# A change to a kernel

A Trainium2 kernel in Tile for eight cores. Each change is traced through the code before it is run; then its result is given, and at the end why.

## The inputs

From the reference program:

~~~python
D_MODEL = 2048
BATCH = 1
SEQ = 256
DEPTH = 2
CHUNK = 64
RET_HEADS = 8
RET_HEAD_DIM = D_MODEL // 16
RET_WIDTH = RET_HEADS * RET_HEAD_DIM
LRU_WIDTH = D_MODEL // 2
LRU_GROUPS = 16
LRU_GROUP_DIM = LRU_WIDTH // LRU_GROUPS
CONV_W = 4
LRU_C = 8.0
MIX_WIDTH = RET_WIDTH + LRU_WIDTH
IN_WIDTH = 4 * RET_WIDTH + 2 * LRU_WIDTH
D_FF = ((8 * D_MODEL // 3 + 255) // 256) * 256
ROPE_BASE = 10000.0
EPS = 1e-6
kernel_name = "hybrid_retention_rglru_swiglu"
_drawn_inputs = setup_float32
def setup_float32(seed: int = 0) -> dict:
    key = jax.random.key(0)
    ks = jax.random.split(key, 20)
    f32 = jnp.float32
    def nrm(k, shape, scale):
        return jax.random.normal(k, shape, f32) * scale
    def gain(k, shape):
        return 1.0 + 0.02 * jax.random.normal(k, shape, f32)
    u = jax.random.uniform(ks[13], (DEPTH, LRU_WIDTH), f32, 0.9, 0.999)
    a0 = u ** (1.0 / LRU_C)
    lam = jnp.log(a0) - jnp.log1p(-a0)
    return {
        "x": nrm(ks[0], (BATCH, SEQ, D_MODEL), 1.0),
        "norm1_g": gain(ks[1], (DEPTH, D_MODEL)),
        "w_in": nrm(ks[2], (DEPTH, D_MODEL, IN_WIDTH), D_MODEL ** -0.5),
        "ret_gn_g": gain(ks[3], (DEPTH, RET_WIDTH)),
        "lru_conv_w": nrm(ks[4], (DEPTH, CONV_W, LRU_WIDTH), CONV_W ** -0.5),
        "lru_conv_b": nrm(ks[5], (DEPTH, LRU_WIDTH), 0.01),
        "lru_wa": nrm(ks[6], (DEPTH, LRU_GROUPS, LRU_GROUP_DIM, LRU_GROUP_DIM), LRU_GROUP_DIM ** -0.5),
        "lru_ba": nrm(ks[7], (DEPTH, LRU_WIDTH), 0.01),
        "lru_wx": nrm(ks[8], (DEPTH, LRU_GROUPS, LRU_GROUP_DIM, LRU_GROUP_DIM), LRU_GROUP_DIM ** -0.5),
        "lru_bx": nrm(ks[9], (DEPTH, LRU_WIDTH), 0.01),
        "lru_lambda": lam,
        "lru_norm_g": gain(ks[10], (DEPTH, LRU_WIDTH)),
        "w_out": nrm(ks[11], (DEPTH, MIX_WIDTH, D_MODEL), MIX_WIDTH ** -0.5),
        "norm2_g": gain(ks[12], (DEPTH, D_MODEL)),
        "ffn_w_gate": nrm(ks[14], (DEPTH, D_MODEL, D_FF), D_MODEL ** -0.5),
        "ffn_w_up": nrm(ks[15], (DEPTH, D_MODEL, D_FF), D_MODEL ** -0.5),
        "ffn_w_down": nrm(ks[16], (DEPTH, D_FF, D_MODEL), D_FF ** -0.5),
        "final_g": gain(ks[17], (D_MODEL,)),
    }
def setup_float32(seed=0):
    import zlib
    import numpy as np
    out = dict(_drawn_inputs(seed))
    spreads = {}
    factors = {'ret_gn_g': 5.821,
     'lru_ba': 21.531,
     'lru_bx': 8.0,
     'lru_norm_g': 3.199,
     'norm2_g': 3.268,
     'final_g': 7.986}
    for name, (base, spread) in spreads.items():
        noise = np.random.default_rng([zlib.crc32(name.encode()), seed]).standard_normal(out[name].shape)
        drawn = base * np.exp(spread * noise) if base else spread * noise
        out[name] = __import__('jax').numpy.asarray(drawn.astype(out[name].dtype))
    for name, factor in factors.items():
        out[name] = (out[name] * factor).astype(out[name].dtype)
    return out
def setup_inputs():
    return {k: jnp.asarray(v).astype(jnp.bfloat16) for k, v in setup_float32(0).items()}
~~~

## The kernel

This version passes the check below. Parts that the changes do not touch are left out, as marked.

~~~python
import numpy as np
import concourse.bass as bass
from concourse import mybir
BF = mybir.dt.bfloat16
F32 = mybir.dt.float32
ALU = mybir.AluOpType
ACTF = mybir.ActivationFunctionType
EIGHT = ("core_a", "core_b", "hbm")
EPS = 1e-6
T, TH, D, NS = 256, 128, 2048, 16
FF = 704
def input_shard_spec():
    last2 = (None, EIGHT)
    return {
        "w_out": (None, None, EIGHT),
        "ffn_w_gate": (None, None, EIGHT),
        "ffn_w_up": (None, None, EIGHT),
        "ffn_w_down": (None, None, EIGHT),
        "ret_gn_g": last2,
        "lru_conv_w": (None, None, EIGHT),
        "lru_conv_b": last2,
        "lru_wa": (None, EIGHT, None, None),
# ... lines 23 to 42 left out
        same = (c // 64) == (a // 64)
# ... lines 44 to 47 left out
class Eng:
    def __init__(self, eng, key, order):
        self._e, self._k, self._o = eng, key, order
    def __getattr__(self, nm):
        f = getattr(self._e, nm)
        if nm in ("partition_id", "snap", "dma_start"):
            return f
        def call(*a, **k):
            self._o.op(self._k, nm, a, k)
            return f(*a, **k)
        return call
class Order:
    LAT = {"V": 0.127, "A": 0.14, "G": 0.1, "P": 0.2}
    def __init__(self, warm):
        self.now = 0.0
        self.at = {}
        self.chains = []
        self.warm = warm
        self.queue = []
        self.head = 0
        self.busy = 1.0
        self.landed = {}
        self.free = {"V": 0.0, "A": 0.0, "G": 0.0, "P": 0.0}
        self.ready = {}
        self.step = 0.0
    @staticmethod
    def cost(key, nm, out, aps, a, k):
        n = int(np.prod(out.shape[1:]))
        psum = any("ps" == x.tensor.name[:2] for x in aps)
        if key == "P":
            return n * 0.000521 * (4 if nm == "matmul" and aps[-1].dtype == F32 else 2 if aps[-1].dtype == F32 else 1)
        if nm == "bn_aggr" or nm == "memset":
            return 0.07
        if nm in ("bn_stats", "tensor_reduce", "tensor_tensor_scan"):
            n = int(np.prod(aps[1].shape[1:])) * (2 if nm == "tensor_tensor_scan" else 1)
        if key == "V":
            ptr = sum(hasattr(x, "tensor") for x in a[2:4]) if nm == "tensor_scalar" else 0
            if nm == "tensor_scalar" and not psum and ptr < 2:
                n /= 2
            return 0.069 + n / 960 + 0.06 * ptr * (n > 1)
        if key == "A":
            return (0.052 if psum else 0.094) + n / 1200 + 0.08 * sum(hasattr(k.get(x), "tensor") for x in ("bias", "scale"))
        return 0.1 + n * 0.0022 if n > 1 else 0.505
    def op(self, key, nm, a, k):
        aps = [x for x in (*a, *k.values()) if hasattr(x, "tensor")]
        if not aps:
            return
        out = aps[0]
        t = max([self.free[key]] + [self.ready.get(x.tensor.name, 0.0) for x in aps[1:]])
        if key == "P":
            t = max(t, self.now)
        e = t + self.cost(key, nm, out, aps, a, k)
        self.free[key] = e
        if key == "P":
            self.now = e
        outs = [out] + ([k["accum_out"]] if "accum_out" in k else [])
        for o in outs:
            self.ready[o.tensor.name] = e + self.LAT[key]
        self.step = max(self.step, e + self.LAT[key])
    def _next(self, busy, i):
        return max(busy, self.queue[i][0] + 1.2) + self.queue[i][1]
    def dma_to(self, t):
        while self.head < len(self.queue) and max(self.busy, self.queue[self.head][0] + 1.2) < t:
            self.busy = self._next(self.busy, self.head)
            self.landed[self.head] = self.busy + 1.75
            self.head += 1
    def sent(self, src, dst, dur):
        t = max(self.free["G"], self.ready.get(src.tensor.name, self.now)) + 0.45
        self.free["G"] = t
        self.dma_to(t + 1.2)
        self.busy = max(self.busy, t) + dur
        self.ready[dst.tensor.name] = self.busy + 0.35
        return self.busy + 0.35
    def arrival(self, i):
        self.dma_to(self.now)
        b = self.busy
        for k in range(self.head, i + 1):
            b = self._next(b, k)
            self.landed[k] = b + 1.75
        return self.landed[i]
    def until_landed(self, i):
        while self.arrival(i) > self.now:
            t = min([self.arrival(i)] + [self._wake(c) for c in self.chains])
            self.idle(t)
            self.due()
    def fire(self, ev, dt=0.0):
        self.at[ev] = self.step
    def fire_at(self, ev, t):
        self.at[ev] = t
    def spawn(self, gen, dt=0.0):
        self.chains.append([self.now + dt, gen, self.now + dt])
    def _wake(self, c):
        return max(c[2], self.at.get(c[0], 1e9)) if isinstance(c[0], str) else c[0]
    def due(self):
        while True:
            ready = [c for c in self.chains if self._wake(c) <= self.now]
            if not ready:
                return
            c = min(ready, key=self._wake)
            try:
                w = self._wake(c)
# ... lines 149 to 151 left out
                if isinstance(y, tuple):
                    c[0] = max(w, self.free[y[0]] - 0.15)
                else:
                    c[0] = y if isinstance(y, str) else self.step if y is None else max(w, self.now) + y
            except StopIteration:
                self.chains.remove(c)
    def until(self, ev):
        self.due()
        while self.at.get(ev, 1e9) > self.now:
            t = min([self.at.get(ev, 1e9)] + [self._wake(c) for c in self.chains])
            assert t < 1e8, ev
            self.idle(t)
            self.due()
    def idle(self, t):
        while t - self.now > 0.45 and self.now > 14:
            self.warm(max(1, min(8, int((t - self.now - 0.2) / 0.07))))
        self.now = max(t, self.now)
    def run(self, gen):
        for _ in gen:
            self.due()
    def drain(self):
        while self.chains:
            self.idle(max(self.now, min(self._wake(c) for c in self.chains)))
            self.due()
def kernel(tc, ins, outs):
    nc = tc.nc
    SP = nc.sync
    sch = Order(None)
    V, A, G, PE = (Eng(e, k, sch) for e, k in ((nc.vector, "V"), (nc.scalar, "A"), (nc.gpsimd, "G"), (nc.tensor, "P")))
# ... lines 181 to 186 left out
    AX = mybir.AxisListType
    I32 = mybir.dt.int32
    def bc(ap, n):
        return ap.unsqueeze(1).to_broadcast([ap.shape[0], n, ap.shape[1]])
    def bcl(ap, n):
        return ap.unsqueeze(2).to_broadcast([ap.shape[0], ap.shape[1], n])
    with (
# ... lines 194 to 196 left out
        tc.sbuf_pool(name="work", bufs=1) as sp,
        tc.psum_pool(name="ps", bufs=3) as pp,
        tc.psum_pool(name="pc", bufs=3) as pcp,
        tc.psum_pool(name="pw", bufs=2) as pwp,
    ):
        def psum(shape, dt=F32, pool=pp):
            t = pool.tile([128, 512], F32, name="ps")
            n = int(np.prod(shape[1:]))
            ap = t[:]
            if dt != F32:
                ap = ap.bitcast(dt)
            ap = ap[: shape[0], :n]
            if len(shape) == 3:
                ap = ap.rearrange("p (a b) -> p a b", a=shape[1])
            return ap
        def cpsum(shape, dt=F32):
            return psum(shape, dt, pcp)
        def work(shape, dt, name, bufs=None):
            return sp.tile(shape, dt, name=name, **({"bufs": bufs} if bufs else {}))
        xbuf = [[xp.tile([128, 8, 128 + 2 * c], BF, name=f"xbuf{h}_{c}") for c in range(2)] for h in range(2)]
        rbuf = [xp.tile([128, 8, TH], BF, name=f"rbuf{h}") for h in range(2)]
        lbuf = [xp.tile([128, 8, 130], BF, name=f"lbuf{h}") for h in range(2)]
        pbuf = [xp.tile([128, 8, TH], BF, name=f"pbuf{h}") for h in range(2)]
        hbuf = [[xp.tile([128, 8, (256, 256, 128)[g]], BF, name=f"hbuf{h}_{g}") for g in range(3)] for h in range(2)]
        qbuf = [xp.tile([128, 4, TH], BF, name=f"qbuf{h}") for h in range(2)]
        fbuf = xp.tile([128, 8, 2], BF, name="fbuf")
        psend = [xp.tile([128, 8, TH], BF, name=f"psend{h}") for h in range(2)]
        xt = [xp.tile([128, D], BF, name=f"xt{h}")[:] for h in range(2)]
        ots = [hbuf[0][0], hbuf[0][1]]
        win = [wp.tile([128, NS, 256], BF, name=f"win{j}") for j in range(3)]
        wout = wp.tile([128, NS, 256], BF, name="wout")
        ta = wp.tile([128, NS, 768], BF, name="wgu_a")
        tu = wp.tile([128, NS, 256], BF, name="wgu_u")
        tg = wp.tile([128, NS, 384], BF, name="wgu_g")
        FOFF = [0, 128, 320, 448, 576]
        wdn = [wp.tile([128, D], BF, name=f"wdn{k}") for k in range(5)]
        wdq = wp.tile([128, 4, 256], BF, name="wdq")
# ... lines 234 to 236 left out
        SYNC = mybir.DependencyInfo(mybir.DependencyClass.Sync, mybir.DependencyReason.DATA)
        stream = []
        keys = {}
        def load(out_ap, in_ap, key=None, first=True, more=False):
            i = SP.dma_start(out=out_ap, in_=in_ap)
            n = 2 * int(np.prod(out_ap.shape)) * (1 if out_ap.dtype == BF else 2)
            depth = 4 if n < 240000 or len(stream) < 14 else 3
            if len(stream) >= depth and first:
                tc.add_manual_dep(i.ins, stream[-depth].name, SYNC, reason="pace")
            if not more:
                stream.append(i.ins)
            keys[key] = len(sch.queue)
            sch.queue.append([sch.now, n / 331e3])
        shared = [t[:] for t in (*xbuf[0], *xbuf[1], *rbuf, *lbuf, *pbuf, *hbuf[0], *hbuf[1], *qbuf, fbuf)]
        with tc.collective(replica_groups=[list(range(8))], shared_outs=shared, sems=46) as cc:
            sem_it = iter(cc.sems)
            def send(dst, src):
                sem = next(sem_it)
                inc = cc.remote_dma_broadcast_einops(dst, src, remote_sem=sem, repeat="R p f -> S p R f")
                cc.wait_inc(sem, inc, acquire=[dst])
                return sch.sent(src, dst, 8 * 2 * int(np.prod(src.shape)) / 360e3)
            def send_half(dst, src):
                sem = next(sem_it)
                inc = cc.remote_dma_broadcast_einops(
                    dst, src, remote_sem=sem, repeat="R (a b) f -> S (R b) a f", sizes={"a": 4}
                )
                cc.wait_inc(sem, inc, acquire=[dst])
                return sch.sent(src, dst, 8 * 2 * int(np.prod(src.shape)) / 360e3)
            def send_a2a(dst, src):
                sem = next(sem_it)
                inc = cc.remote_dma_broadcast_einops(dst, src, remote_sem=sem, rearrange="R P S F -> S P R F")
                cc.wait_inc(sem, inc, acquire=[dst])
                return sch.sent(src, dst, 2 * int(np.prod(src.shape)) / 360e3)
            xv = x[0].rearrange("(h p) d -> p h d", p=128)
            junk = wdn[0][:]
            def load_x(h):
                for q in range(2):
                    load(xt[h][:, q * 1024 : (q + 1) * 1024], xv[:, h, q * 1024 : (q + 1) * 1024], f"x{h}")
            load_x(0)
            eye = cp.tile([128, 128], F32, name="eye")
            A.dma_start(out=eye[:], in_=eye_d[:, :])
            g1r = cp.tile([16, 128], BF, name="g1r")
            A.dma_start(out=g1r[:], in_=ins["norm1_g"][0].rearrange("(s p) -> s p", p=128))
            tiny = cp.tile([128, 1], F32, name="tiny")
# ... lines 281 to 295 left out
            def load_win(l, j):
                W = ins["w_in"][l].rearrange("(s p) c -> p s c", p=128)
                for sl in S4:
                    load(win[j][:, sl], W[:, sl, bass.ds(wcol[j], 256)], f"win{l}{j}")
            def load_wout(l):
                W = ins["w_out"][l].rearrange("(s p) c -> p s c", p=128)
                for sl in S4:
                    load(wout[:, sl], W[:, sl], f"wout{l}")
            def load_gu(l, part):
                Wg = ins["ffn_w_gate"][l].rearrange("(s p) c -> p s c", p=128)
                Wu = ins["ffn_w_up"][l].rearrange("(s p) c -> p s c", p=128)
                for sl in S4 if part == 0 else S2:
                    if part == 0:
                        load(ta[:, sl, 0:320], Wg[:, sl, 0:320])
                        load(tu[:, sl], Wu[:, sl, 0:256], f"gu{l}0")
                    else:
                        load(tg[:, sl], Wg[:, sl, 320:704])
                        load(ta[:, sl, 320:768], Wu[:, sl, 256:704], f"gu{l}1")
                        keys[f"gu{l}1_{sl.start // 2}"] = keys[f"gu{l}1"]
            def load_dn(l):
                W = ins["ffn_w_down"][l].rearrange("(r f) c -> f r c", r=8)
                for k in range(5):
                    if k == 4:
                        for r in range(8):
                            q = W[256:320, r].rearrange("(a b) c -> b a c", a=4)
                            load(wdq[r * 16 : r * 16 + 16], q, more=r < 7, first=r == 0)
                    for q in range(2):
                        r = slice(q * 4, q * 4 + 4)
                        load(wdn[k][:].rearrange("p (r f) -> p r f", r=8)[:, r], W[FOFF[k] : FOFF[k] + 128, r], f"dn{l}{k // 2}")
# ... lines 325 to 327 left out
            rot = cp.tile([128, 2, T], F32, name="rot")
            load(rot[:], rot_d[:, :, :])
            load_x(1)
            dec = cp.tile([128, 2, 128], F32, name="dec")
# ... lines 332 to 335 left out
            fg = cp.tile([128, 256], BF, name="fg")
            eyeb = cp.tile([128, 128], BF, name="eyeb")
            V.tensor_copy(eyeb[:], eye[:])
            swb = cp.tile([128, 128], BF, name="swb")
            V.tensor_copy(swb[:, 0:64], eye[:, 64:128])
            V.tensor_copy(swb[:, 64:128], eye[:, 0:64])
            ones = cp.tile([128, 128], F32, name="ones")
            V.memset(ones[:], 1.0)
            zz = cp.tile([1, 512], BF, name="zz")
            V.memset(zz[:], 0.0)
            mhalf = cp.tile([128, 1], F32, name="mhalf")
            V.memset(mhalf[:], -0.5)
            onec = cp.tile([128, 1], BF, name="onec")
            V.memset(onec[:], 1.0)
            g1c = cp.tile([128, 16], F32, name="g1c")
            pg1 = cpsum([128, 16], BF)
            PE.transpose(pg1, g1r[:], eyeb[0:16, 0:16])
            V.tensor_copy(g1c[:], pg1)
            NR = 26
            prm = cp.tile([NR, 128], BF, name="prm")
            rows = {}
            nrow = 0
            def prow(nm, n, ap):
                nonlocal nrow
                G.dma_start(out=prm[nrow : nrow + n], in_=ap)
                rows[nm] = nrow
                nrow += n
# ... lines 363 to 371 left out
            wax = cp.tile([128, 2, 2, 128], BF, name="wax")
            G.memset(wax[:], 0.0)
            def load_wax():
                yield "q0"
                for j, nm in enumerate(("lru_wa", "lru_wx")):
                    for g in range(2):
                        G.dma_start(
                            out=wax[g * 64 : (g + 1) * 64, :, j, g * 64 : (g + 1) * 64],
                            in_=ins[nm][:, g].rearrange("l i j -> i l j"),
                        )
                sch.free["G"] += 2.4
                sch.fire_at("wax", sch.free["G"] + 2.0)
                G.memset(psend[1][:], 0.0)
            pcol = cp.tile([128, NR], F32, name="pcol")
            cbb = cp.tile([128, 2], BF, name="cbb")
            lf = cp.tile([128, 2], F32, name="lf")
            l1 = cp.tile([128, 2], F32, name="l1")
            ca = cp.tile([128, 2], F32, name="ca")
            cpos = cp.tile([128, 2], F32, name="cpos")
            c2a = cp.tile([128, 2], F32, name="c2a")
            hb_ = cp.tile([128, 4], F32, name="hb_")
            hgn = cp.tile([128, 2], F32, name="hgn")
            hng = cp.tile([128, 2], F32, name="hng")
            cwd = cp.tile([128, 2, 4, 128], BF, name="cwd")
            wg = cp.tile([128, 2, 2, 4, 128], BF, name="wg")
            def col(nm, i=0, n=1):
                r = rows[nm] + i
                return pcol[:, r : r + n]
            def late_consts():
                pt_ = cpsum([128, NR], BF)
                PE.transpose(pt_, prm[0:NR], eyeb[0:NR, 0:NR])
                yield
                V.tensor_copy(pcol[:], pt_)
# ... lines 405 to 414 left out
                for l in range(2):
                    for j in range(2):
                        PE.matmul(pb[:, j * 2 + l : j * 2 + l + 1], wax[:, l, j], cbb[:, l : l + 1], start=True, stop=True)
                for j in range(2):
                    V.tensor_tensor(wg[:, 0, j], bc(wax[:, 0, j], 4), bcl(col("cw", 0, 4), 128), ALU.mult)
                yield
                V.tensor_tensor(hb_[:], pb, col("ba", 0, 4), ALU.add)
                V.tensor_scalar(hb_[:], hb_[:], 0.5, None, ALU.mult)
                V.tensor_scalar(l1[:], col("lam", 0, 2), -1.0, 0.0, ALU.mult, ALU.max)
                V.tensor_tensor(l1[:], l1[:], lf[:], ALU.add)
                V.tensor_scalar(ca[:], l1[:], -4.0, None, ALU.mult)
# ... lines 426 to 432 left out
            def warm(n):
                p = cpsum([128, 128])
                for _ in range(n):
                    PE.matmul(p, eyeb[:], eyeb[:], start=True, stop=True)
            sch.warm = warm
            def first(costs):
                return min(costs, key=lambda k: max(sch.free[k], sch.step) + costs[k])
            def copy(dst, src, pool=False):
                n = int(np.prod(dst.shape[1:]))
                c = {"V": n / 960 + 0.07, "A": n / 1200 + 0.1}
                if pool:
                    c["G"] = 0.1 + n / 960
                k = first(c)
                A.copy(dst, src) if k == "A" else (V if k == "V" else G).tensor_copy(dst, src)
            def scale(dst, src, by):
                n = int(np.prod(dst.shape[1:]))
                if first({"V": n / 960 + 0.13, "A": n / 1200 + 0.13}) == "A":
                    A.activation(dst, src, ACTF.Copy, scale=by)
                else:
                    V.tensor_scalar(dst, src, by, None, ALU.mult)
            pide = nc.tensor.partition_id()
            xcol = nc.tensor.snap(pide.with_bounds(min_val=0, max_val=7) * 256)
            rpe = nc.tensor.snap(((pide >> 1) + 3) & 3)
            rst = [None, None]
            rcol = [None, None]
            xtm = [None, None]
            def rsqrt_col(dst, src):
                G.tensor_tensor(dst, src, mhalf[:], ALU.pow)
            def row_of(h, rc, ev):
                dg = work([128, 128], F32, "dg", bufs=2)
                V.tensor_scalar(dg[:], eye[:], rc[:], None, ALU.mult)
                yield
                p = cpsum([128, 128])
                PE.matmul(p, ones[:], dg[:], start=True, stop=True)
                yield
                r = work([128, TH], F32, "rst", bufs=4)
                copy(r[:], p)
                rst[h] = r
                sch.fire(ev, 0.3)
            def col_of(buf):
                ss = work([128, 1], F32, "ss", bufs=2)
                rc = work([128, 1], F32, "rc", bufs=4)
                V.tensor_reduce(ss[:], buf, AX.XY, ALU.add)
                yield
                rsqrt_col(rc[:], ss[:])
                yield
                return rc
            def rstd_chain(h, ev):
                rc = yield from col_of(xbuf[h][1][:, :, 128:129])
                yield from row_of(h, rc, ev)
            def stat(dst, src):
                V.tensor_scalar(dst, src, EPS / 8, None, ALU.add)
            def load_x0(h):
                ss = work([128, 1], F32, "ss", bufs=2)
                sq4 = work([128, 4], F32, "sq4", bufs=2)
                for q in range(4):
                    qs = slice(q * 512, (q + 1) * 512)
                    A.activation(junk[:, qs], xt[h][:, qs], ACTF.Square, scale=D**-0.5, accum_out=sq4[:, q : q + 1])
                    p = psum([128, 4, 128], BF)
                    for i in range(4):
                        s = q * 4 + i
                        PE.transpose(p[:, i], xt[h][:, s * 128 : (s + 1) * 128], eyeb[:])
                    V.tensor_tensor(x0T[h][:, q * 4 : q * 4 + 4], p, bcl(g1c[:, q * 4 : q * 4 + 4], TH), ALU.mult)
                    yield
                sch.fire(f"x0{h}")
                rc = work([128, 1], F32, "rc", bufs=4)
                V.tensor_reduce(ss[:], sq4[:], AX.X, ALU.add)
                V.tensor_scalar(ss[:], ss[:], EPS, None, ALU.add)
                sch.free["G"] = max(sch.free["G"], 7.0)
                rsqrt_col(rc[:], ss[:])
                sch.fire(f"q{h}")
                yield
                yield from row_of(h, rc, f"r0{h}")
            def xT(l, h):
                if l == 0:
                    return [(s, x0T[h][:, s]) for s in range(NS)]
                return [(2 * r + c, xbuf[h][c][:, r, 0:TH]) for c in range(2) for r in range(8)]
            def stage_in(l, h):
                if l > 0:
                    sch.spawn(rstd_chain(h, f"r{l}{h}"), 0.7)
                for j in range(3):
                    if h == 0:
                        sch.until_landed(keys[f"win{l}{j}"] - 2)
                    p = psum([128, 2, TH])
                    for e in range(2):
                        for i, (s, xs) in enumerate(xT(l, h)):
                            PE.matmul(p[:, e], win[j][:, s, e * 128 : (e + 1) * 128], xs, start=i == 0, stop=i == NS - 1)
                            if i % 4 == 3:
                                yield
                    sch.spawn(in_evac(l, h, j, p), 0.25)
            def in_evac(l, h, j, p):
                yield f"r{l}{h}"
                V.tensor_tensor(psend[h][:, bass.ds(pslot[j], 2)], p, bc(rst[h][:], 2), ALU.mult)
                yield
                if j == 2:
                    sch.fire_at(f"p{l}{h}", send_a2a(pbuf[h][:], psend[h][:]))
                    sch.spawn(lru_chain(l, h))
                    sch.spawn(ret_chain(l, h))
            def slot(h, r, half, j):
                return pbuf[h][:, bass.ds(r[j] + half * 4, 1)].squeeze(1)
            hist = work([128, 2, 3], BF, "hist")
            kT = [None, None]
            vS = [None, None]
            hst = [None, None]
            def lru_chain(l, h):
                yield f"p{l}{h}"
                if (l, h) == (0, 1):
                    yield "y00 made"
                xs = pbuf[h][:, bass.ds(rpe + 4, 1)].squeeze(1)
                pg = cpsum([128, 3, TH])
                for i in range(3):
                    for j in (3, 2, 1, 0):
                        w = wg[:, l, i, j] if i < 2 else cwd[:, l, j]
                        PE.matmul(pg[:, i, 3 - j : TH], w, xs[:, 0 : TH - 3 + j], start=j == 3, stop=j == 0 and h == 0)
                    if h == 1:
                        for j in (2, 1, 0):
                            w = wg[:, l, i, j] if i < 2 else cwd[:, l, j]
                            PE.matmul(pg[:, i, 0 : 3 - j], w, hist[:, l, j:3], start=False, stop=j == 0)
                yield
                th = work([128, 2, TH], F32, "th", bufs=2)
                A.activation(th[:, 0], pg[:, 0], ACTF.Tanh, bias=hb_[:, l : l + 1], scale=0.5)
                sd = {}
                yield
                z = work([128, TH], F32, "a2")
                tl = work([128, TH], F32, "tl")
                A.activation(z[:], th[:, 0], ACTF.Exp, bias=c2a[:, l : l + 1], scale=c2a[:, l : l + 1])
                A.activation(tl[:], th[:, 0], ACTF.Tanh, bias=cpos[:, l : l + 1], scale=cpos[:, l : l + 1])
                sch.spawn(lru_side(l, h, pg, th, sd))
                yield
                V.scalar_tensor_tensor(z[:], z[:], 1.0, tl[:], ALU.add, ALU.mult)
# ... lines 563 to 596 left out
                pq = cpsum([128, 1])
                PE.matmul(pq, sq[:], onec[:], start=True, stop=True)
                yield
                stat(pay[:, 128:129], pq)
                yield
                sch.fire_at(f"m{l}{h}", send(lbuf[h][:], pay[:]))
            def lru_side(l, h, pg, th, sd):
                yield ("A",)
# ... lines 605 to 629 left out
            def ret_chain(l, h):
# ... lines 631 to 643 left out
                for i in range(2):
                    PE.matmul(pqk[:, i], eyeb[:], t2[i][:, 0], start=True, stop=False)
                    PE.matmul(pqk[:, i], swb[:], t2[i][:, 1], start=False, stop=True)
                pv = cpsum([128, 128], BF)
                PE.transpose(pv, vf[:], eyeb[:])
                yield
                copy(qk[:], pqk)
# ... lines 651 to 656 left out
                psc = cpsum([128, nk, TH])
                PE.matmul(psc[:, 0], qk[:, 1], qk[:, 0], start=True, stop=True)
                if h == 1:
                    PE.matmul(psc[:, 1], kT[0][:, 1], qk[:, 0], start=True, stop=True)
                yield
                gf = work([128, TH], F32, "gf", bufs=2)
# ... lines 663 to 668 left out
                po = cpsum([128, 128])
                PE.matmul(po, sc[:, 0], v[:], start=True, stop=h == 0)
                if h == 1:
                    PE.matmul(po, sc[:, 1], vS[0][:], start=False, stop=True)
                yield
                bs = work([128, 6], F32, "bs")
                mv = work([128, 2], F32, "mv")
                V.bn_stats(bs[:], po)
                yield
                V.bn_aggr(mv[:], bs[:])
                yield
                V.tensor_scalar(mv[:, 1:2], mv[:, 1:2], EPS, None, ALU.add)
                V.scalar_tensor_tensor(tg[:], tg[:], 1.0, gf[:], ALU.add, ALU.mult)
                yield
                rv = work([128, 1], F32, "rv", bufs=2)
                rsqrt_col(rv[:], mv[:, 1:2])
                yield
                on = work([128, 128], BF, "on")
                V.tensor_scalar(on[:], po, mv[:, 0:1], rv[:], ALU.subtract, ALU.mult)
                yield
                pt = cpsum([128, 128], BF)
                PE.transpose(pt, on[:], eyeb[:])
                yield
                pay = work([128, TH], BF, "rpay", bufs=2)
                V.scalar_tensor_tensor(pay[:], pt, hgn[:, l : l + 1], tg[:], ALU.mult, ALU.mult)
                yield
                t = send(rbuf[h][:], pay[:])
                sch.spawn(wo_base(l, h), t - sch.now)
            wot = [None, None]
            def wo_base(l, h):
                while sch.arrival(keys[f"wout{l}"]) > sch.now:
                    yield sch.arrival(keys[f"wout{l}"]) - sch.now + 0.01
                p = psum([128, 256], pool=pwp)
                for c in range(2):
                    cs = slice(c * 128, (c + 1) * 128)
                    if l == 0:
                        PE.matmul(p[:, cs], eyeb[:], xt[h][:, bass.ds(xcol + c * 128, 128)], start=True, stop=False)
                    for rr in range(8):
                        PE.matmul(p[:, cs], rbuf[h][:, rr], wout[:, rr, cs], start=l == 1 and rr == 0, stop=rr == 7)
                sch.spawn(wo_lru(l, h))
                yield
                t = work([128, 256], F32, "wot", bufs=2)
                if l == 0:
                    copy(t[:], p)
                else:
                    V.tensor_tensor(t[:], p, xtm[h][:], ALU.add)
                wot[h] = t
                sch.fire(f"b{l}{h}", 0.3)
            def wo_lru(l, h):
                yield f"m{l}{h}"
                sch.spawn(wo_col(l, h))
                p = psum([128, 256])
                for rr in range(8):
                    PE.matmul(p, lbuf[h][:, rr, 0:TH], wout[:, 8 + rr], start=rr == 0, stop=rr == 7)
                sch.spawn(wo_evac(l, h, p), 0.2)
                if (l, h) == (0, 1):
                    load_wout(1)
            def wo_col(l, h):
                rcol[h] = yield from col_of(lbuf[h][:, :, 128:129])
                sch.fire(f"c{l}{h}")
            def wo_evac(l, h, p):
                yield f"b{l}{h}"
                yield f"c{l}{h}"
                xn = work([128, 256], F32, f"xtm{h}", bufs=2)
                xtm[h] = xn
                V.scalar_tensor_tensor(xn[:], p, rcol[h][:], wot[h][:], ALU.mult, ALU.add)
                yield
                yield from publish(h, xn, col("n2", l * 2, 2), f"y{l}{h}")
            def publish(h, xn, gc, ev):
                pays = [work([128, 128 + 2 * c], BF, f"xpay{c}", bufs=2) for c in range(2)]
                pts = [cpsum([128, 128]) for _ in range(2)]
                for c in range(2):
                    PE.transpose(pts[c], xn[:, c * 128 : (c + 1) * 128], eye[:])
                ss = work([128, 1], F32, "xss", bufs=2)
                jk = work([128, 256], F32, "xjk")
                A.activation(jk[:], xn[:], ACTF.Square, scale=D**-0.5, accum_out=ss[:])
                yield
                V.memset(pays[1][:, 129:130], 0.0)
                V.tensor_scalar(pays[0][:], pts[0], gc[:, 0:1], None, ALU.mult)
                scale(pays[1][:, 0:128], pts[1], gc[:, 1:2])
                stat(pays[1][:, 128:129], ss[:])
                sch.fire(f"{ev} made")
                yield
                send(xbuf[h][0][:], pays[0][:])
                sch.fire_at(ev, send(xbuf[h][1][:], pays[1][:]) - 0.4)
            def stage_gu(l, h, gi):
                if gi == 0:
                    sch.spawn(rstd_chain(h, f"s{l}{h}"), 0.7)
                if (l, h, gi) == (0, 0, 1):
                    yield from stream_gu(l, h)
                    return
                nt = 2 if gi < 2 else 1
                sch.until_landed(keys[f"gu{l}{min(gi, 1)}"] - 2)
                p = psum([128, 4, TH])
                xs_ = xT(1, h)
                def mm(o, wt, c):
                    for i, (s, xs) in enumerate(xs_):
                        PE.matmul(o, wt[:, s, c : c + 128], xs, start=i == 0, stop=i == NS - 1)
                        if i % 4 == 3:
                            yield
                for t in range(nt):
# ... lines 770 to 772 left out
                    else:
                        yield from mm(p[:, t], tg, ((gi - 1) * 2 + t) * 128)
                        yield from mm(p[:, nt + t], ta, 384 + ((gi - 1) * 2 + t) * 128)
                sch.spawn(glu(l, h, gi, p[:, 0:nt], p[:, nt : 2 * nt]), 0.25)
                if gi == 1:
                    p2 = psum([128, TH])
                    yield from mm(p2, ta, 256)
                    sch.spawn(glu(l, h, 3, p2[0:64], p2[64:128]), 0.25)
            def stream_gu(l, h):
                b1, b2 = (psum([128, 512]) for _ in range(2))
                for b in (b1, b2):
                    PE.matmul(b, zz[:, 0:128], zz[:], start=True, stop=False)
                p, p2 = (b.rearrange("p (t f) -> p t f", t=4) for b in (b1, b2))
                outs_ = [(p[:, 0], tg, 0), (p[:, 2], ta, 384), (p[:, 1], tg, 128), (p[:, 3], ta, 512)]
                outs_ += [(p2[:, 0], ta, 256), (p2[:, 1], tg, 256), (p2[:, 2], ta, 640)]
                xs_ = sorted(xT(1, h), key=lambda t: t[0])
                for q in range(8):
                    sch.until_landed(keys[f"gu{l}1_{q}"])
                    for i, (o, wt, c) in enumerate(outs_):
                        for s, xs in xs_[2 * q : 2 * q + 2]:
                            PE.matmul(o, wt[:, s, c : c + 128], xs, start=False, stop=s == NS - 1 and i in (3, 6))
                        if i % 2:
                            yield
                        if q == 7 and i == 3:
                            sch.spawn(glu(l, h, 1, p[:, 0:2], p[:, 2:4]), 0.25)
                sch.spawn(glu(l, h, 3, p2[0:64, 0], p2[64:128, 0]), 0.25)
                sch.spawn(glu(l, h, 2, p2[:, 1:2], p2[:, 2:3]), 0.25)
            def glu(l, h, gi, pg, pu):
                yield f"s{l}{h}"
# ... lines 802 to 818 left out
                else:
                    t = send(hbuf[h][gi][:], hv[:].rearrange("p t f -> p (t f)"))
                sch.fire_at(f"H{l}{h}{gi}", t)
            dnp = [None, None]
            def stage_dn(l, h, g):
                split = h == 1
                if g == 0:
                    if split:
                        dnp[h] = [psum([128, 128], pool=pwp) for _ in range(2)]
                    else:
                        dnp[h] = [psum([128, 256], pool=pwp)]
                sch.until_landed(keys[f"dn{l}{g}"])
                if g < 2:
                    ks = [(hbuf[h][g][:, r, t * 128 : (t + 1) * 128], wdn[2 * g + t][:, r * 256 : (r + 1) * 256]) for t in range(2) for r in range(8)]
                else:
                    ks = [(qbuf[h][:, a], wdq[:, a]) for a in range(4)]
                    ks += [(hbuf[h][2][:, r], wdn[4][:, r * 256 : (r + 1) * 256]) for r in range(8)]
                for c, p in enumerate(dnp[h]):
                    for i, (xs, w) in enumerate(ks):
                        wc = w[:, c * 128 : (c + 1) * 128] if split else w
                        PE.matmul(p, xs, wc, start=g == 0 and i == 0, stop=g == 2 and i == len(ks) - 1)
                        if i % 2:
                            yield
                    if g == 2:
                        if c == 0:
                            xtm_, xtm[h] = xtm[h], work([128, 256], F32, f"xtm{h}", bufs=2)
                            xss = work([128, 2], F32, "xss", bufs=2)
                        if split:
                            sch.spawn(dn_evac(l, h, p, xtm_, xtm[h], xss, c), 0.2)
                        else:
                            sch.spawn(dn_all(l, h, p, xtm_, xtm[h], xss), 0.2)
            def dn_all(l, h, p, xo, xn, xss):
                V.scalar_tensor_tensor(xn[:], p, 0.5, xo[:], ALU.mult, ALU.add)
                yield
                if l == 0:
                    yield from publish(h, xn, col("n1", 0, 2), f"x1{h}")
                    return
                pays = [work([128, 128 + 2 * c], BF, f"fpay{c}", bufs=2) for c in range(2)]
                jk = work([128, 256], F32, "xjk")
                A.activation(jk[:], xn[:], ACTF.Square, scale=D**-0.5, accum_out=xss[:, 0:1])
                V.memset(pays[1][:, 129:130], 0.0)
                for c in range(2):
                    V.tensor_tensor(pays[c][:, 0:128], xn[:, c * 128 : (c + 1) * 128], fg[:, c * 128 : (c + 1) * 128], ALU.mult)
                yield
                send(xbuf[h][0][:], pays[0][:])
                stat(pays[1][:, 128:129], xss[:, 0:1])
                yield
                t = send(xbuf[h][1][:], pays[1][:])
                yield t - sch.now
                yield from finish(h, xbuf[h][1][:, :, 128:129])
            def dn_evac(l, h, p, xo, xn, xss, c):
                cs = slice(c * 128, (c + 1) * 128)
                V.scalar_tensor_tensor(xn[:, cs], p, 0.5, xo[:, cs], ALU.mult, ALU.add)
                yield
                jk = work([128, 128], F32, f"xjk{c}")
                A.activation(jk[:], xn[:, cs], ACTF.Square, scale=D**-0.5, accum_out=xss[:, c : c + 1])
                ev = f"t{l}{h}"
                if c == 0:
                    sch.fire(ev)
                if l == 0:
                    pt = cpsum([128, 128])
                    PE.transpose(pt, xn[:, cs], eye[:])
                    yield
                    pay = work([128, 128 + 2 * c], BF, f"xpay{c}", bufs=2)
                    V.tensor_scalar(pay[:, 0:128], pt, col("n1", c), None, ALU.mult)
                    if c == 1:
                        V.memset(pay[:, 129:130], 0.0)
                        yield ev
                        V.scalar_tensor_tensor(pay[:, 128:129], xss[:, 0:1], EPS / 8, xss[:, 1:2], ALU.add, ALU.add)
                    yield
                    t = send(xbuf[h][c][:], pay[:])
                    if c == 1:
                        sch.fire_at(f"x1{h}", t - 0.5)
                    return
                pay = work([128, 128], BF, f"fpay1{c}")
                V.tensor_tensor(pay[:], xn[:, cs], fg[:, cs], ALU.mult)
                yield
                send(xbuf[h][c][:] if c == 0 else xbuf[h][c][:, :, 0:128], pay[:])
                if c == 1:
                    yield ev
                    fs = work([128, 2], BF, "fs")
                    V.memset(fs[:, 1:2], 0.0)
                    V.scalar_tensor_tensor(fs[:, 0:1], xss[:, 0:1], EPS / 8, xss[:, 1:2], ALU.add, ALU.add)
                    yield
                    t = send(fbuf[:], fs[:])
                    sch.fire_at("last", sch.step)
                    yield t - sch.now
                    yield from finish(h, fbuf[:, :, 0:1])
            def finish(h, stats):
                fs = yield from col_of(stats)
                if h == 0:
                    yield "last"
                ot = ots[h]
                ov = out[0, h * TH : (h + 1) * TH].rearrange("p (r f) -> p r f", r=8)
                for i in range(4):
                    r = slice(2 * i, 2 * i + 2)
                    E = A if i % 2 and h == 1 else V
                    for k in range(2):
                        o = ot[:, r, k * 128 : (k + 1) * 128]
                        if E is A:
                            A.activation(o, xbuf[h][k][:, r, 0:128], ACTF.Copy, scale=fs[:])
                        else:
                            V.tensor_scalar(o, xbuf[h][k][:, r, 0:128], fs[:], None, ALU.mult)
                        if h == 0:
                            yield
                    (A if E is A else SP).dma_start(out=ov[:, r], in_=ot[:, r])
            plan = [("in", 1, 0), ("in", 1, 1)]
            plan += [("gu", 0, 0, gi) for gi in range(2)] + [("dn", 0, 0, c) for c in range(3)]
            plan += [("gu", 0, 1, gi) for gi in range(3)] + [("dn", 0, 1, c) for c in range(3)]
            plan += [("gu", 1, 0, gi) for gi in range(3)] + [("gu", 1, 1, gi) for gi in range(3)]
            plan += [("dn", 1, 0, c) for c in range(3)] + [("dn", 1, 1, c) for c in range(3)]
            def start(st):
                nm, l, h = st[:3]
                if nm == "dn":
                    if st[3] and ("dn", l, h, st[3] - 1) in plan:
                        return 1e9
                    evs, key = [f"H{l}{h}{g}" for g in ((0,), (1,), (3, 2))[st[3]]], f"dn{l}{st[3]}"
                elif nm == "gu":
                    evs, key = [f"y{l}{h}"], f"gu{l}{min(st[3], 1)}"
                else:
                    evs, key = [f"x{l}{h}"], f"win{l}0"
                if key not in keys:
                    return 1e9
                return max([sch.at.get(e, 1e9) for e in evs] + [0 if st == ("gu", 0, 0, 1) else sch.arrival(keys[key] - 2)])
            fn = {"in": stage_in, "gu": stage_gu, "dn": stage_dn}
            with tc.manual_schedule(engines={mybir.EngineType.PE, mybir.EngineType.DVE, mybir.EngineType.Activation, mybir.EngineType.Pool}):
                sch.now = 3.5
                V.memset(psend[0][:], 0.0)
                p = cpsum([128, 128])
                PE.matmul(p, eyeb[:], psend[0][:, bass.ds(rpe + 4, 1)].squeeze(1), start=True, stop=True)
                for nm, e, f in (("v", V, V.tensor_copy), ("g", G, G.tensor_copy), ("a", A, A.copy)):
                    for i in range(3):
                        first_ = work([128, 8], BF, "first" + nm, bufs=1)
                        f(first_[:], psend[0][:, bass.ds(rsl[nm][i] + 4, 1), 0:8].squeeze(1))
                sch.spawn(load_x0(0))
                sch.spawn(load_wax())
                sch.spawn(late_consts(), 6.0)
                sch.spawn(load_x0(1), sch.arrival(keys["x1"]) - sch.now)
                for h in range(2):
                    sch.until(f"x0{h}")
                    sch.run(stage_in(0, h))
                load_dn(0)
                for j in range(3):
                    load_win(1, j)
                left = {("gu", 0): 4, ("gu", 1): 5, ("dn", 0): 6}
                while plan:
                    sch.due()
                    ts = [start(st) for st in plan]
                    ok = [i for i, t in enumerate(ts) if t <= sch.now + 0.2]
                    if not ok:
                        t = min(ts + [sch._wake(c) for c in sch.chains])
                        assert t < 1e8
                        sch.idle(t)
                        continue
                    st = plan.pop(ok[0])
                    sch.run(fn[st[0]](*st[1:]))
                    if st[1] == 0:
                        for k in [("dn", 0)] if st[0] == "dn" else [("gu", i) for i in range(2) if i or st[3] < 2]:
                            left[k] -= 1
                            if not left[k]:
                                load_dn(1) if st[0] == "dn" else load_gu(1, k[1])
                                if st[0] == "dn":
                                    load(fg[:], ins["final_g"][:].partition_broadcast(128))
                sch.drain()
~~~

## The check

Each version is built for the chip and then run in the instruction-level simulator with its race detector on. The run must end, and the outputs must be finite and agree with the reference within bounds. A version can fail by a data race, a semaphore race, a deadlock, NaN or inf, wrong values, a read of memory that it has not written, or a refusal by the build. The simulator fills memory that was never written with NaN and refuses most reads of bytes that still belong to an earlier tile. Tile gives a tile its slot at its first write; tiles of one tag take their slots in the order in which the code first writes them, while other ready work may be reordered; a deadlock over slots is found when the kernel is built.

## Change 1, to the kernel above

~~~diff
--- before.py
+++ after.py
@@ -493,7 +493,7 @@
                         s = q * 4 + i
                         PE.transpose(p[:, i], xt[h][:, s * 128 : (s + 1) * 128], eyeb[:])
                     V.tensor_tensor(x0T[h][:, q * 4 : q * 4 + 4], p, bcl(g1c[:, q * 4 : q * 4 + 4], TH), ALU.mult)
-                    yield
+                    yield 0.62 if h else None
                 sch.fire(f"x0{h}")
                 rc = work([128, 1], F32, "rc", bufs=4)
                 V.tensor_reduce(ss[:], sq4[:], AX.X, ALU.add)
@@ -509,7 +509,24 @@
                 return [(2 * r + c, xbuf[h][c][:, r, 0:TH]) for c in range(2) for r in range(8)]
             def stage_in(l, h):
                 if l > 0:
-                    sch.spawn(rstd_chain(h, f"r{l}{h}"), 0.7)
+                    sch.spawn(rstd_chain(h, f"r{l}{h}"), max(0.7, sch.at[f"x{l}{h}"] - sch.now) if h else 0.7)
+                if (l, h) == (1, 1):
+                    ps = [psum([128, 2, TH]) for _ in range(3)]
+                    for p in ps:
+                        PE.matmul(p, zz[:, 0:128], zz[:, 0:256], start=True, stop=False)
+                    for c in range(2):
+                        if c:
+                            sch.until(f"x{l}{h}")
+                        for j in range(3):
+                            for e in range(2):
+                                for i, (s, xs) in enumerate(xT(l, h)[8 * c : 8 * c + 8]):
+                                    w = win[j][:, s, e * 128 : (e + 1) * 128]
+                                    PE.matmul(ps[j][:, e], w, xs, start=False, stop=c == 1 and e == 1 and i == 7)
+                                    if i % 4 == 3:
+                                        yield
+                            if c:
+                                sch.spawn(in_evac(l, h, j, ps[j]), 0.25)
+                    return
                 for j in range(3):
                     if h == 0:
                         sch.until_landed(keys[f"win{l}{j}"] - 2)
@@ -717,7 +734,7 @@
             def wo_lru(l, h):
                 yield f"m{l}{h}"
                 sch.spawn(wo_col(l, h))
-                p = psum([128, 256])
+                p = psum([128, 256], pool=pwp if (l, h) == (1, 0) else pp)
                 for rr in range(8):
                     PE.matmul(p, lbuf[h][:, rr, 0:TH], wout[:, 8 + rr], start=rr == 0, stop=rr == 7)
                 sch.spawn(wo_evac(l, h, p), 0.2)
@@ -887,8 +904,7 @@
                         V.scalar_tensor_tensor(pay[:, 128:129], xss[:, 0:1], EPS / 8, xss[:, 1:2], ALU.add, ALU.add)
                     yield
                     t = send(xbuf[h][c][:], pay[:])
-                    if c == 1:
-                        sch.fire_at(f"x1{h}", t - 0.5)
+                    sch.fire_at(f"x1{h}" if c else "x11a", t)
                     return
                 pay = work([128, 128], BF, f"fpay1{c}")
                 V.tensor_tensor(pay[:], xn[:, cs], fg[:, cs], ALU.mult)
@@ -936,7 +952,7 @@
                 elif nm == "gu":
                     evs, key = [f"y{l}{h}"], f"gu{l}{min(st[3], 1)}"
                 else:
-                    evs, key = [f"x{l}{h}"], f"win{l}0"
+                    evs, key = ["x11a" if h else "x10"], f"win{l}0"
                 if key not in keys:
                     return 1e9
                 return max([sch.at.get(e, 1e9) for e in evs] + [0 if st == ("gu", 0, 0, 1) else sch.arrival(keys[key] - 2)])
~~~

### Trace

1. The diff, hunk by hunk.
- `load_x0`: `yield 0.62 if h else None` alters the model wake time for h = 1 only.
- `stage_in`: a new delay for `rstd_chain`; a new branch for (1, 1) with three `pp` tiles `ps` (tag "ps", bufs 3), zeroing matmuls from `zz`, then two passes over `xbuf[1][c]`.
- `wo_lru`: the (1, 0) tile moves from `pp` to `pwp` (bufs 2).
- `dn_evac`: event "x11a" fires at c = 0, and "x11" fires at `t` instead of `t - 0.5`.
- `start`: stage ("in", 1, 1) now starts on "x11a".

2. The timed yield. `due` sets `c[0] = max(w, self.now) + y` for a number, so `load_x0(1)` resumes 0.62 later per trip, with the same instructions and operands. Could `stage_in(0, 1)` be traced before `x0T[1]` is complete? `sch.until(f"x0{h}")` precedes it, and `sch.fire(f"x0{h}")` follows the fourth trip. That pair closes it.

3. The zeroing matmul. `psum([128, 2, TH])` takes `ap[:128, :256]` and rearranges it to [128, 2, 128], a contiguous 256 fp32 columns of one bank. The moving operand `zz[:, 0:256]` is [1, 256] bf16 and the stationary `zz[:, 0:128]` is [1, 128], both in SBUF. They are written by `V.memset(zz[:], 0.0)` before any stage. The output is 128 partitions × 256 columns, which equals 2 × 128 and stays below 512. The output has two free dims and the moving operand has one. Whether the builder compares shapes dim by dim is not printed, and the Trainium skill does not say. The element counts and addresses agree.

4. Accumulation. The Trainium skill, "PSUM — Partial Sum Buffer", states that a first matmul clears the written-bits of its whole bank, and that later ones add where the bit is set.
- Each `ps[j]` has its own bank. Its one `start=True` matmul writes zeros to columns 0 to 255 and sets those bits.
- Every later matmul has `start=False`, so both halves e = 0 and e = 1 add onto zero.
- `xT(1, 1)` lists c = 0 first (s = 0, 2, …, 14), then c = 1 (s = 1, 3, …, 15). The slices `[0:8]` and `[8:16]` split exactly there.
- Trip c=0, j=0, e=0, i=0 uses `win[0][:, 0, 0:128]` with `xbuf[1][0][:, 0, 0:128]`.
- Trip c=1, j=1, e=0, i=3 uses s = 7 with `xbuf[1][1][:, 3, 0:128]`.
- The last trip, c=1, j=2, e=1, i=7, uses s = 15.
- Each half gets 16 terms, as before. `stop` falls on the last matmul of each bank, and `in_evac` is spawned after it.

5. The dictionary lookup. `sch.at[f"x{l}{h}"]` is evaluated for l = 1, h = 1, that is `sch.at["x11"]`, at the first line of `stage_in(1, 1)`. For h = 0 the conditional gives 0.7 without a lookup. Is "x11" present at that moment? If it is absent, the trace raises an error. The stage now starts when `sch.at["x11a"] <= sch.now + 0.2`, where "x11a" is the modelled landing time of the c = 0 send. "x11" is entered when the c = 1 chain executes its send. The two model times have to be compared.

6. Model times in `stage_dn(0, 1, 2)`. `ks` holds 4 + 8 = 12 matmuls per c, each costing 128 × 0.000521 = 0.067, so 0.8 per c. Let T0 be the end of c = 0. Then c = 1 ends at T1 ≥ T0 + 0.8. The lines of `due` that set `self.step` before a chain resumes are left out, so these times are estimates from the printed costs.
- c = 0 chain: wake at T0 + 0.2.
- The V op costs 0.069 + 0.133, plus 0.127, giving T0 + 0.53.
- The fp32 transpose costs 0.133 + 0.2, giving about T0 + 0.9.
- `V.tensor_scalar(pay…)` costs 0.26 + 0.127, giving about T0 + 1.3.
- `sent` adds 0.45, then 8·2·16384/360e3 = 0.73, then 0.35. So "x11a" ≥ T0 + 2.8, and the stage starts no earlier than T0 + 2.6.
- c = 1 chain: the same steps from T1, plus two small V ops, execute the send near T1 + 1.4 to T1 + 1.6.
- The c = 0 transpose also advances `self.now` by 0.133, so T1 is about T0 + 0.93 and the send executes near T0 + 2.3 to T0 + 2.5.

7. Can the main loop jump past the c = 1 chain? It idles to `min(ts + [sch._wake(c) …])` and calls `sch.due()` first, so every chain step due before the start is run. Plan order puts ("in", 1, 1) ahead of the "gu" stages of layer 1, and those wait on "y10" or "y11". A queued DMA in `dma_to` only delays "x11a". On these estimates "x11" is present, with a margin of 0.1 to 0.3.

8. Trace order of reads. With "x11" entered, `send(xbuf[1][1])` has been traced. `rstd_chain` reads `xbuf[1][1][:, :, 128:129]` after it, and the c = 1 matmuls follow `sch.until("x11")`. The c = 0 matmuls read `xbuf[1][0]` after its own `cc.wait_inc(sem, inc, acquire=[dst])`. `in_evac` yields on "r11" before reading `rst[1]`. The number of sends is unchanged, so `sems=46` still suffices.

9. Slots of `pp`. All three are first written at once, so no cycle arises there if each earlier `pp` tile has its readers traced ahead.
- The (1, 0) stage tiles are read in `in_evac(1, 0, j)`, with `stage_dn(0, 1, …)` in between.
- The "gu" (0, 1) tiles are read by `glu`, partly left out. Its events gate the "dn" stages, which precede this one.
- A chain that allocates from `pp` inside the stage would need a fourth slot, and its matmul would block the PE ahead of the matmuls that free one. The one such chain is `wo_lru(1, 0)`, and the hunk moves it to `pwp`. `warm` uses `cpsum`.

10. Slots of `pwp`. The two `dnp[1]` tiles of layer 0 are read only by the first V op of `dn_evac`, traced at T0 + 0.2 and T1 + 0.2. Could `wo_base(1, 0)` write a third tile while both stand open?
- It follows `stage_in(1, 0)`, the all-to-all send, `ret_chain` and a further send. It is an unchanged allocation, but "x11" and "x11a" affect timing only after T1, and `load_x0` shifts only the start.
- `wo_lru(1, 0)` is spawned after those matmuls and its `wot` evacuation follows at the next yield. Its tile is therefore at most the second live one once both `dnp` tiles are read.
- Its reader `wo_evac` waits on "b10" and "c10", neither of which needs a further `pwp` slot.
- `wo_base(1, 1)` then finds the freed slot.
- If `wo_lru(1, 0)` were traced before T0, a cycle would arise. The printed lines do not fix that time, since `lru_chain` is partly left out. The chain has many serial steps and two sends, which points to a later time.

11. Weighing. No fault is certain on the printed lines. Three are possible: a missing "x11" key or a shape refusal at the zeroing matmul, which would both be met at build, and then a slot cycle in `pwp`. The riskiest new access is the `start=False` accumulation into `ps[j][:, e]`, closed by the `start=True` zero matmul over columns 0 to 255. The early read of `xbuf[1][0]` is closed by the `wait_inc` in `send`. The forecast is a pass.

Verdict before the run: it passes the check (chance of passing: 66 in 100).

### Result

The version passed the check.

## Why change 1 passed

A near version deadlocked:

~~~text
concourse.bass_interp.DeadlockException: Deadlock detected!
Tile ps_1986 (needed by I-1987, InstMatmult from kernel.py::57) is waiting for a slot of tag 'ps' (without tag= or offset=, a tile's tag is its name) of pool 'ps' (bufs=3); all of that tag's slots are held by ps_1945, ps_1946, ps_1947.
If the tiles on a line above must be live at the same time, raise bufs= for their tag or give some of them another tag.
Core 0, ins I-1988, InstMatmult from kernel.py::57 deadlocked waiting for instruction I-1987, InstMatmult from kernel.py::57 to start in instruction I-1988
[cut]
~~~

From that version to this one:

~~~diff
--- before.py
+++ after.py
@@ -735,5 +735,5 @@
                 yield f"m{l}{h}"
                 sch.spawn(wo_col(l, h))
-                p = psum([128, 256])
+                p = psum([128, 256], pool=pwp if (l, h) == (1, 0) else pp)
                 for rr in range(8):
                     PE.matmul(p, lbuf[h][:, rr, 0:TH], wout[:, 8 + rr], start=rr == 0, stop=rr == 7)
~~~

The new (1, 1) branch takes every slot of one tag at once: `ps = [psum([128, 2, TH]) for _ in range(3)]` draws from `tc.psum_pool(name="ps", bufs=3)`, and the zeroing matmuls first write all three tiles back to back. A tile keeps its slot until its last reader, here the V multiply in `in_evac`, which follows `stop=c == 1 and e == 1 and i == 7`. During the stage's yields and `sch.until(f"x{l}{h}")`, other chains trace their instructions.

The near version kept `p = psum([128, 256])` in `wo_lru`, a fourth tile of that tag. The message shows ps_1986 waiting for a slot held by ps_1945, ps_1946 and ps_1947. The list `ps` is the only printed place that takes three tiles of that pool in a row, and the `wo_lru(1, 0)` tile is the only allocation in which the two versions differ. I-1988 waits for I-1987 to start, so the matmuls that finish `ps`, placed later in the PE order under `tc.manual_schedule`, cannot run and no slot is released.

The rule comes from the message: tiles live together must fit the tag's `bufs`, or take another tag. The line `pool=pwp if (l, h) == (1, 0) else pp` moves that tile to the two-slot pool, whose `dnp[1]` tiles are read by the first op of `dn_evac`, before "x11a" and "x11" fire. In the earlier passing kernel, `stage_in` took one tile per j and spawned `in_evac` after each.

On a chip. No chip run of this version is shown, and a pass in the simulator leaves that open.

The trace in hindsight. Step 9 decided it. One statement in step 10 is false as written. "If `wo_lru(1, 0)` were traced before T0, a cycle would arise" holds only while both `dnp[1]` tiles are written and unread; before their first write those tiles hold no slot. Steps 6, 7, 9 and 10 rested on left-out lines (`due`, `glu`, `lru_chain`) and timing estimates. The pass settles the "x11" lookup, the zeroing matmul's shape and the `pwp` cycle for this build.

To carry over. When a change makes a stage hold all `bufs` slots of a PSUM tag at once, list every other allocation from that tag that can be traced between the first write and the last read. One such matmul in a fixed PE order, traced ahead of the matmuls that would free a slot, blocks them.
